# A change to a kernel

A Trainium2 kernel in Tile. Each change is traced through the code before it is run; then its result is given, and at the end why.

## The inputs

From the reference program:

~~~python
D_MODEL = 1024
BATCH = 1
SEQ = 2048
DEPTH = 1
DEC_BATCH = 8
DEC_SEQ = 4
PAST_LEN = 8192
PAGE_SIZE = 128
HEAD_DIM = 64
N_ATT_HEADS = 8
ATT_WIDTH = N_ATT_HEADS * HEAD_DIM
ATT_SCALE = HEAD_DIM ** -0.5
DILATED_GROUPS = ((128, 1), (512, 4), (2048, 16))
WINDOW_MAX = 2048
BAND_BLOCK = 128
ROPE_THETA = 10000.0
N_RET_HEADS = 4
RET_QK_DIM = 64
RET_V_DIM = 128
RET_QK_WIDTH = N_RET_HEADS * RET_QK_DIM
RET_V_WIDTH = N_RET_HEADS * RET_V_DIM
RET_CHUNK = 128
MIX_WIDTH = RET_V_WIDTH + ATT_WIDTH
IN_WIDTHS = (RET_QK_WIDTH, RET_QK_WIDTH, RET_V_WIDTH, RET_V_WIDTH, ATT_WIDTH, ATT_WIDTH, ATT_WIDTH)
IN_WIDTH = 2 * RET_QK_WIDTH + 2 * RET_V_WIDTH + 3 * ATT_WIDTH
D_FF = -(-8 * D_MODEL // (3 * 256)) * 256
N_MOD = 6
EPS = 1e-6
kernel_name = 'hymba_retention_dilated_attn_step'
_drawn_inputs = setup_inputs
def setup_inputs(seed: int = 0) -> dict:
    key = jax.random.key(seed)
    ks = jax.random.split(key, 18)
    buf = min(WINDOW_MAX, PAST_LEN)
    def nrm(k, shape, scale):
        return jax.random.normal(k, shape, jnp.float32) * scale
    return {
        'x_prompt': nrm(ks[0], (BATCH, SEQ, D_MODEL), 1.0),
        'x_sample': nrm(ks[1], (DEC_BATCH, DEC_SEQ, D_MODEL), 1.0),
        'cache_attn_k': nrm(ks[2], (DEPTH, DEC_BATCH, buf, N_ATT_HEADS, HEAD_DIM), 1.0),
        'cache_attn_v': nrm(ks[3], (DEPTH, DEC_BATCH, buf, N_ATT_HEADS, HEAD_DIM), 1.0),
        'state_ret': nrm(ks[4], (DEPTH, DEC_BATCH, N_RET_HEADS, RET_QK_DIM, RET_V_DIM), 1.0),
        'c_prompt': nrm(ks[5], (BATCH, D_MODEL), 1.0),
        'c_sample': nrm(ks[6], (DEC_BATCH, D_MODEL), 1.0),
        'w_ada': nrm(ks[7], (DEPTH, D_MODEL, N_MOD * D_MODEL), 0.5 * D_MODEL ** -0.5),
        'b_ada': nrm(ks[8], (DEPTH, N_MOD * D_MODEL), 0.02),
        'norm1_g': 1.0 + nrm(ks[9], (DEPTH, D_MODEL), 0.02),
        'w_in': nrm(ks[10], (DEPTH, D_MODEL, IN_WIDTH), D_MODEL ** -0.5),
        'w_out': nrm(ks[11], (DEPTH, MIX_WIDTH, D_MODEL), MIX_WIDTH ** -0.5),
        'norm2_g': 1.0 + nrm(ks[12], (DEPTH, D_MODEL), 0.02),
        'w_gate': nrm(ks[13], (DEPTH, D_MODEL, D_FF), D_MODEL ** -0.5),
        'w_up': nrm(ks[14], (DEPTH, D_MODEL, D_FF), D_MODEL ** -0.5),
        'w_down': nrm(ks[15], (DEPTH, D_FF, D_MODEL), D_FF ** -0.5),
        'final_g': 1.0 + nrm(ks[16], (D_MODEL,), 0.02),
    }
def setup_inputs(seed=0):
    import zlib
    import numpy as np
    out = dict(_drawn_inputs(seed))
    spreads = {}
    factors = {'cache_attn_k': 2.982, 'norm2_g': 8.0, 'final_g': 2.853}
    for name, (base, spread) in spreads.items():
        noise = np.random.default_rng([zlib.crc32(name.encode()), seed]).standard_normal(out[name].shape)
        drawn = base * np.exp(spread * noise) if base else spread * noise
        out[name] = jnp.asarray(drawn.astype(out[name].dtype))
    for name, factor in factors.items():
        out[name] = (out[name] * factor).astype(out[name].dtype)
    return out
~~~

## The kernel

This version passes the check below. Parts that the changes do not touch are left out, as marked.

~~~python
from contextlib import ExitStack
import concourse.bass as bass
import concourse.tile as tile
from concourse import mybir
from concourse._compat import with_exitstack
F32 = mybir.dt.float32
F32R = mybir.dt.float32r
AF = mybir.ActivationFunctionType
ALU = mybir.AluOpType
PSUM = bass.MemoryType.PSUM
DRAM = bass.MemoryType.DRAM
T, DM, NS, NB, NT4 = 2048, 1024, 32, 8, 4
HD, NAH, NRH, RV = 64, 8, 4, 128
# ... lines 14 to 19 left out
TP = (0, 4, 10)
# ... lines 21 to 24 left out
def _constants():
# ... lines 26 to 34 left out
    def rot(pos):
        out = np.zeros((len(pos), 2, 3, 2, 32), f)
        for i, fr in enumerate((rfreq, afreq)):
            ang = pos.astype(f)[:, None] * fr[None, :]
            co, si = np.cos(ang.astype(np.float64)).astype(f), np.sin(ang.astype(np.float64)).astype(f)
            for v, s in enumerate((f(1.0), f(0.125))):
# ... lines 41 to 84 left out
def hybrid_step(ctx: ExitStack, tc: tile.TileContext, i: dict, o: dict):
# ... lines 86 to 106 left out
        def pools(name, bufs, space=None):
# ... lines 108 to 119 left out
    d_v = dram.tile([T, NAH, 128], F32R, name="d_v")
# ... lines 121 to 125 left out
    d_B = [[dram.tile([128, 7, 4, n], F32R, name=f"d_B{p}{a}") for a in range(2)] for p, n in enumerate(NCH)]
    d_ff = [dram.tile([128, T + NS], F32, name=f"d_ff{f}") for f in range(NFF)]
    d_mx = [dram.tile([2, T], F32, name=f"d_mx{h}") for h in range(NAH)]
    d_den = [dram.tile([2, T], F32, name=f"d_den{h}") for h in range(NAH)]
    d_nm = [dram.tile([2, T], F32R, name=f"d_nm{h}") for h in range(NAH)]
# ... lines 131 to 145 left out
    def rotate(dst, src, tab, kind, tmp_pool, np_, name):
        t1 = tmp_pool.tile([np_, 512], F32, tag="rt1", name="rt1")
        t2 = tmp_pool.tile([np_, 512], F32, tag="rt2", name="rt2")
        if kind == 0:
# ... lines 150 to 155 left out
        else:
            s = 1 if kind == 1 else 0
# ... lines 158 to 168 left out
    def ada_put(seg, half, v):
        ks = slice(4 * half, 4 * half + 4)
        which = seg // 3
        if seg in (0, 3):
            dve.tensor_copy(modB[which][:, ks], v)
        else:
            g = ng[which][:, ks].rearrange("p (k o) -> p k o", o=1)
            dve.scalar_tensor_tensor(modA[which][:, ks], v, 1.0, g.to_broadcast([128, 4, 9]), ALU.add, ALU.mult)
    def phase_in(after):
        P, close_late = group("left")
# ... lines 179 to 183 left out
        P, close_weights = group("left")
        wh0 = P("whl0", 1)
        wraw = P("wraw", 3)
        P, close_early = group("left")
# ... lines 188 to 192 left out
        jk = P("jk", 1)
# ... lines 194 to 268 left out
        def ada_mm(x):
# ... lines 270 to 277 left out
            for y, a in enumerate(ahl):
# ... lines 279 to 309 left out
        def rest_mm(x):
# ... lines 311 to 318 left out
            if q == 2:
                b = B["b", n] = jk.tile([128, DM], F32, tag="j", name="ab")[0:9, 0:512]
# ... lines 321 to 338 left out
        def sumsq(x, key, np_):
            s3 = s3s[key] = sm.tile([128, 3], F32, tag="s3", name="s3")[0:np_]
            junk = jk.tile([128, DM], F32, tag="j", name="junk")[0:np_]
# ... lines 342 to 370 left out
        def norm_h(t, h, ks=slice(0, 8), eng=pool):
# ... lines 372 to 374 left out
            act.copy(hh[:, ks], h[:, ks])
            eng.tensor_tensor(hl[:, ks], h[:, ks], f32(hh[:, ks]), ALU.subtract)
# ... lines 377 to 405 left out
        def qk_T(t, which, hi, lo):
            for a, s in enumerate((hi, lo)):
# ... lines 408 to 421 left out
        def gemm(t, j, part=None, between=None):
            hi, lo = whls[j]
            hh, hl = hTs[t]
            ks = range(8)
            if part == 0:
                EARLY[t] = psz.tile([128, 512], F32, tag="z", name="z")
                ks = range(4)
            elif t in EARLY:
                part = 1
                ks = range(4, 8)
            ps = EARLY.pop(t) if part == 1 else EARLY[t] if part == 0 else psz.tile([128, 512], F32, tag="z", name="z")
            for k in ks:
# ... lines 434 to 437 left out
            for k in ks:
# ... lines 439 to 478 left out
        def sample_chunk(c, j):
            hi, lo = whls[j]
            ps = psz.tile([128, 512], F32, tag="z", name="zsps")
            for w_i, w in enumerate((hi, lo)):
# ... lines 483 to 504 left out
        for a in range(2):
            vst.append(one.tile([128, NAH, 128], F32R, name=f"vst{a}"))
# ... lines 507 to 519 left out
        at = {
            2: [(load_x, 1)],
            3: [(wl,)],
            4: [(norm_a, 0), (wl,), (load_bada, AO[3])],
            5: [(wl,)],
            6: [(norm_x, 0)],
# ... lines 526 to 533 left out
        for x in range(18):
# ... lines 535 to 541 left out
            if 0 <= n < 2:
                for y, f in enumerate((ada_T, ada_end)):
# ... lines 544 to 555 left out
            ada_T(3)
            ada_end(3)
            begin(0, 1)
        gemm(0, 0, 0, last)
        ws(dve)
        gemm(1, 0, 0)
        norm_x(2)
        norm_a(3)
        begin(1, 1)
        ws(dve)
        ws(dve)
        load_tab(0, 0)
        dma(rots, i["k_rots"])
        load_x(4)
        pend = []
        for j, (hf, c) in enumerate(jobs):
            final = j == len(jobs) - 1
            late = j >= len(jobs) - 2
            if final:
                close_weights()
            elif late:
                close_early()
            for s in range(8):
                t = hf * 8 + s
                if late:
                    next(after)
                load_next()
                tn, cn = (t + 1, c) if s < 7 else (jobs[j + 1][0] * 8, jobs[j + 1][1]) if not final else (0, 1)
                if cn in (0, 3, 4):
                    load_tab(tn, cn)
                m = {(0, 0): s + 2, (0, 4): s, (0, 5): s + 8}.get((hf, c))
                end = 8 if c == 0 else 16
                first = hf == 0 and c == 0
                nb = None
                if m is not None:
                    if m + 2 < end and (c != 4 or s >= 6):
                        norm_a(m + 2)
                    if m + 1 < end and (c != 4 or s >= 7):
                        norm_x(m + 1)
                    if m + 3 < end and (c != 4 or s >= 5):
                        load_x(m + 3)
                if first and s == 5:
                    load_xs()
                    sumsq(XS["x"], "s", NS)
                if first and s == 6:
                    xs_x()
                split_next(dve if c == 0 else None)
                if m is not None and m < end and c != 4 and j + s:
                    nb = norm_b(m)
                if first and s == 7:
                    xs_b()
                ps = gemm(t, j)
                if j + s == 0:
                    nb = norm_b(m)
                if late:
                    next(after)
                if hf == 0 and 1 <= j <= 4:
                    rest_T()
                    for x in range(32):
                        if x * 3 // 4 == 8 * j - 8 + s:
                            rest_mm(x)
                            rest_split(x + 2)
                            rest_load(x + 4)
                elif j == 0 and s == 7:
                    for x in range(2):
                        rest_load(x)
                        rest_split(x)
                        rest_load(x + 2)
                if nb:
                    norm_h(*nb)
                if len(pend) > 1 or pend and c == 5:
                    e = pend.pop(0)
                    (qk_T if len(e) > 2 else r_T)(*e)
                e = evac(t, c, ps)
                if e:
                    pend.append(e)
                tick()
            if hf == 0:
                sample_chunk(c, j)
            whls.pop(j)
        settle()
        close_late()
    def attention(after):
        LAG = 3
        EV = range(0, 20, 2)
        DV = [EV] + [(10, 12)] * 6 + [EV]
# ... lines 642 to 648 stand in the diff
        names = ("kst", "qhh", "qll", "k2")
        sets = [[ro.tile([128, T], F32R, name=f"{n}0") for n in names]]
        H = {}
        def load_qk(h):
            d = H[h] = {}
            ks, qh, ql, k2 = sets[h % 3]
            r = slice(h * 64, h * 64 + 64)
            for a in range(2):
                dma(ks[64 * a:64 * a + 64], d_qk[1][a][r, :])
                dma(qh[64 * a:64 * a + 64], d_qk[0][0][r, :])
            dma(ql[0:64], d_qk[0][1][r, :])
            if h > 2:
                dma(ql[64:66], d_z)
            dma(k2[0:64], d_qk[1][0][r, :])
            d.update(ks=ks, qh=qh, ql=ql, k2=k2, m=mp.tile([128, 48], F32, tag="m", name="m"))
        def load_v16(h):
            dma(v16[:, :, 0:128], d_v[:, h, :].rearrange("(p r) d -> p r d", r=16))
        def load_v(h):
            dma(v1s[h % 2][:, :, 0:128], d_v[:, h, :].rearrange("(b p) d -> p b d", p=128))
            for b in range(4):
                dma(v4s[h % 2][:, 4 * b:4 * b + 4, 0:128], d_v[512 * b:512 * b + 512, h, :].rearrange("(p r) d -> p r d", r=4))
        def unit(dil, b, r=0):
            if dil == 16:
                return 16, r, False, False, r, 32 + r
            if dil == 1:
                return 1, 128 * b, b > 0, b < 15, b, b
            return 4, 512 * b + r, b > 0, b < 3, 4 * b + r, 16 + 4 * b + r
        groups = [[unit(16, 0, 4 * g + r) for r in range(4)] for g in range(4)]
        for b in range(4):
            for j in range(2):
                groups.append([unit(4, b, 2 * j + e) for e in range(2)])
# ... lines 680 to 685 stand in the diff
            off = 0
            todo = []
            for step, t0, prev, _, _, mc in groups[gi]:
                n = 256 if prev else 128
                s = ps[:, off:off + n]
                off += n
# ... lines 692 to 700 stand in the diff
                                         op0=ALU.add, op1=ALU.max, accum_out=d["m"][:, mc:mc + 1])
        def stats1(h):
            d = H[h]
            m = d["m"]
            pt = pS.tile([128, 512], F32, tag="s", name="mT")
            pe.transpose(pt[0:16, 0:128], m[:, 0:16], ident)
            mt = mp.tile([16, 128], F32, tag="mt", name="mt")
            dve.tensor_copy(mt, pt[0:16, 0:128])
            d["mt"] = mt
        def stats1w(h):
            d = H[h]
            dma(d_mx[h][1].rearrange("(b p r) -> p b r", b=4, r=4), d["m"][:, 16:32].rearrange("p (b r) -> p b r", r=4))
            dma(d_mx[h][0].rearrange("(b p) -> b p", p=128), d["mt"])
        def stats1r(h):
            r = H[h]["r"] = mp.tile([128, 2, 16], F32, tag="r", name="mr")
            dma(r, d_mx[h].rearrange("s (p j) -> p s j", j=16))
        def stats2(h):
            d = H[h]
            r = d["r"]
            dve.tensor_tensor(r[:, 0], r[:, 0], r[:, 1], ALU.max)
            dve.tensor_tensor(r[:, 0], r[:, 0], d["m"][:, 32:48], ALU.max)
            n = mp.tile([128, 2, 16], F32R, tag="n", name="mn")
            dve.tensor_scalar(n[:, 0], r[:, 0], -1.0, None, ALU.mult)
            dve.scalar_tensor_tensor(n[:, 1], r[:, 0], -1.0, f32(n[:, 0]), ALU.mult, ALU.subtract)
            d["n"] = n
        def stats2w(h):
            dma(d_nm[h].rearrange("s (p j) -> p s j", j=16), H[h]["n"])
        def stats2r(h):
            dma(H[h]["ql"][64:66], d_nm[h])
        def weights(h, gi):
            d = H[h]
            ps = pB.tile([128, 512], F32, tag="b", name="aB")
            off = 0
            ns = [256 if u[3] else 128 for u in groups[gi]]
            mk = maskr
            if len(set(ns)) == 1:
                m_ = mk[:, 0:ns[0]].rearrange("p (o n) -> p o n", o=1).to_broadcast([128, len(ns), ns[0]])
                pe.matmul(ps[:, 0:sum(ns)].rearrange("p (o n) -> p o n", o=len(ns)), identr, m_, start=True, stop=False)
            else:
                pe.matmul(ps[:, 0:384], identr, mk, start=True, stop=False)
            for x, (step, t0, _, nxt, kt, _) in enumerate(groups[gi]):
                n = ns[x]
                s = ps[:, off:off + n]
                off += n
# ... lines 745 to 752 stand in the diff
            po, pi = p[:, 0:off], ps[:, 0:off]
            if groups[gi][0][0] == 1:
                po = po.rearrange("p (e r i) -> p e r i", r=4, i=32)
                pi = pi.rearrange("p (e i r) -> p e r i", r=4, i=32)
            act.activation(po, pi, AF.Exp)
            act.copy(hi[:, 0:off], p[:, 0:off])
            (dve if gi in DV[h] else pool).tensor_tensor(lo[:, 0:off], p[:, 0:off], f32(hi[:, 0:off]), ALU.subtract)
            return h, gi, hi, lo
        ACC = {}
        def values(h, gi, hi, lo):
            d = H[h]
            if gi == 0:
                d["y"] = yp.tile([66, T], F32, tag="y", name="y")
            bank = (gi - 4) // 4
            if gi < 4:
                ACC["d"] = pA.tile([128, 512], F32, tag="A", name="acc")
            todo = []
            off = 0
            for j, (step, t0, _, nxt, kt, _) in enumerate(groups[gi]):
                n = 256 if nxt else 128
                for e in range(n // 128):
                    q0 = t0 + 128 * step * e
                    cs = slice(off + 128 * e, off + 128 * e + 128)
                    if step == 16:
                        todo.append(("d", slice(128 * j, 128 * j + 128), step, kt, cs))
                    else:
                        todo.append((q0 // 512, q0 % 512 // (128 if step == 1 else 1), step, kt, cs))
                off += n
            for x, (b, oc, step, kt, cs) in enumerate(todo):
                v = {16: v16, 1: v1s[h % 2], 4: v4s[h % 2]}[step]
                if b not in ACC:
                    ACC[b] = pA.tile([128, 512], F32, tag="A", name="acc")
                    first = True
                else:
                    first = x == 0 and gi < 4
                left = [y for y in todo[x + 1:] if y[0] == b]
                last = not left and (b == "d" or (gi - 4) % 4 == 3 and b == bank)
                if step == 16:
                    o_ = ACC[b][:, oc]
                elif step == 4:
                    o_ = ACC[b][:, 128 * oc:128 * oc + 128]
                else:
                    o_ = ACC[b].rearrange("p (r w i) -> p w r i", r=4, w=4)[:, oc]
                ph, pl = hi[:, cs], lo[:, cs]
                if step == 1:
                    ph, pl = (a.rearrange("p (r i) -> p r i", r=4) for a in (ph, pl))
                pe.matmul(o_[0:66], v[:, kt, 64:130], ph, start=first, stop=False)
                pe.matmul(o_[0:64], v[:, kt, 0:64], ph, start=False, stop=False)
                pe.matmul(o_[0:66], v[:, kt, 64:130], pl, start=False, stop=last)
            if gi < 4:
                ov = d["y"].rearrange("p (u r) -> p r u", r=16)[:, 4 * gi:4 * gi + 4]
                act.copy(ov, ACC.pop("d")[0:66].rearrange("p (r u) -> p r u", r=4))
            elif (gi - 4) % 4 == 3:
                s = slice(512 * bank, 512 * bank + 512)
                y = d["y"][:, s].rearrange("p (i r) -> p r i", r=4)
                dve.tensor_tensor(y, ACC.pop(bank)[0:66].rearrange("p (r i) -> p r i", r=4), y, ALU.add)
                return h, bank
            return None
        def dq(h):
            return act if h == NAH - 1 else None
        def den1(h):
            dma(d_den[h][0:1, :], H[h]["y"][64:65, :], dq(h))
        def den1r(h):
            t = H[h]["dn"] = fin.tile([128, 16], F32, tag="dn", name="dn")
            dma(t, d_den[h][0].rearrange("(p n) -> p n", n=16), dq(h))
        def den2(h):
            t = H[h]["dn"]
            dve.reciprocal(t, t)
        def den2w(h):
            dma(d_den[h][1].rearrange("(p n) -> p n", n=16), H[h]["dn"], dq(h))
        def den2r(h):
            load_rb(h, 0)
            load_rb(h, 1)
        def load_rb(h, q):
            rb = H[h]["rb", q] = rbp.tile([64, 512], F32, tag="rb", name="rb")
            dma(rb, d_den[h][1:2, 512 * q:512 * q + 512].to_broadcast([64, 512]), dq(h))
        def finish(h, bank):
            s = slice(512 * bank, 512 * bank + 512)
            if bank < 2:
                load_rb(h, bank + 2)
            rb = H[h]["rb", bank]
            dve.tensor_tensor(rb, H[h]["y"][0:64, s], rb, ALU.mult)
            rb = H[h].pop(("rb", bank))
            if h == NAH - 1:
                dma(d_mix[h * 64:, s], rb, act)
            else:
                later(d_mix[h * 64:h * 64 + 64, s], rb)
            if bank == 3:
                H.pop(h)
        def ones(t):
            for x, v in ((3, 1.0), (2, 0.0)):
                dve.tensor_scalar(t[x][64:66], zero[64:66, 0:1].to_broadcast([2, T]), v, None, ALU.add)
        def add_set():
            P, close = group("right")
            closes.append(close)
            p = P("aset", 1)
            sets.append([p.tile([128, T], F32R, name=f"{n}{len(sets)}") for n in names])
            ones(sets[-1])
        closes = []
        dma(mask, i["k_mask"])
        junk = jk.tile([128, 512], F32, tag="j", name="junk")[:, 0:256]
        dma(junk, i["k_maskt"])
        load_qk(0)
        act.copy(maskr[:, 0:256], junk)
        act.copy(maskr[:, 256:384], f32(maskr[:, 0:128]))
# ... lines 858 to 863 stand in the diff
                yield
            for f in (stats1, stats1w, None, stats1r, None, stats2, stats2w, None, stats2r):
                if f:
                    f(h)
                yield
        WAIT = 7
        C1 = 25
        for _ in range(WAIT):
            yield
        calls = WAIT
        for _ in early(0):
            calls += 1
            if calls == 17:
                add_set()
                load_qk(1)
            yield
        ahead = early(1)
        while calls < 32:
            calls += 1
            if calls >= C1:
                next(ahead)
            yield
# ... lines 886 to 895 stand in the diff
        v1s = [lo1.tile([128, 16, 130], F32R, name=f"v1{a}") for a in range(2)]
        v4s = [lo1.tile([128, 16, 130], F32R, name=f"v4{a}") for a in range(2)]
        P, close_pb = group("right")
        pB = P("apB", 2, PSUM)
        closes.append(close_pb)
        for t in [v16] + v1s + v4s:
            pool.tensor_scalar(t[:, :, 128:130], zero[:, 0:32].rearrange("p (b d) -> p b d", d=2), 1.0, None, ALU.add)
# ... lines 903 to 908 stand in the diff
        AFTER_LAST = (0, 1, 2, 3, 4), 5
        last = NAH * NG + LAG - 1
        for n in range(last + 8):
            tick()
            h, s = divmod(n, NG)
            if 0 <= h < NAH:
                q.append(weights(h, s))
                if s == 0 and h + 2 < NAH:
                    load_qk(h + 2)
# ... lines 918 to 923 stand in the diff
                for x, f in enumerate((stats1, stats1w, None, stats1r, None, stats2, stats2w, None, stats2r)):
                    if f and sa == AN + x:
                        f(ha)
            for f in due.pop(n, []):
                f()
            if q and (len(q) > LAG or h == NAH):
                a = q.pop(0)
                f = values(*a)
                if f and f[1] == 3:
                    den, fin0 = AFTER_LAST if a[0] == NAH - 1 else AFTER
                    for x, g in zip(den, (den1, den1r, den2, den2w, den2r)):
                        if x:
                            due.setdefault(n + x, []).append(lambda h=a[0], g=g: g(h))
                        else:
                            g(a[0])
                    for b in range(4):
                        due.setdefault(n + fin0 + b // 2, []).append(lambda h=a[0], b=b: finish(h, b))
                if a[1] == 3 and a[0] + 1 < NAH:
                    load_v16(a[0] + 1)
                if a[1] == NG - 1 and a[0] + 2 < NAH:
                    load_v(a[0] + 2)
                if a[0] == 0 and a[1] == 4:
                    load_v(1)
            if n == NAH * NG - 1:
                while closes:
                    closes.pop()()
                close_right()
                next(after)
            if n == last:
                close_left()
            if n >= NAH * NG:
                next(after)
        settle()
        close_low()
    def mixing(after, R):
        P, close_right = group("right")
        one = P("mo", 1)
        zin = P("mz", 5)
        qkp = P("mqk", 5)
        wk = P("mw", 2)
        smr = P("ms", 4)
        P, close_banks = group("right")
        pR = P("mpR", 3, PSUM)
        pS = P("mpS", 2, PSUM)
        intra = one.tile([128, 4, 128], F32, name="intra")
        epx = one.tile([128, 4], F32, name="epx")
        qpad = [one.tile([128, 4, 128], F32, name=f"qpad{a}") for a in range(5)]
        xz = one.tile([128, 4], F32, name="xz")
        rs = one.tile([128, 2, 128], F32, name="rstate")
        S = {}
        def r0_(c):
            if c < 16:
                z = zin.tile([128, 1280], F32, tag="z", name="rz")
                kT = qkp.tile([128, 2, 128], F32, tag="kT", name="rkT")
                cs = slice(c * 128, c * 128 + 128)
                for e in range(2):
                    dma(qpad[c % 5][64 * e:64 * e + 64, e::2], d_rT[0:256, cs].rearrange("(k e d) n -> e d k n", e=2, d=64)[e])
                dma(kT, d_rT[256:512, cs].rearrange("(k p) n -> p k n", p=128))
                dma(z, d_r[cs, :])
                S[c] = {"z": z, "kT": kT}
        def r1(c):
            d = S[c]
            kz = d["kz"] = wk.tile([128, 256], F32, tag="kz", name="kz")
            pool.tensor_tensor(kz.rearrange("p (h d) -> p h d", d=64), d["z"][:, 0:256].rearrange("p (h d) -> p h d", d=64),
                               xz.rearrange("p (h o) -> p h o", o=1).to_broadcast([128, 4, 64]), ALU.mult)
        def r2(c):
            d = S[c]
            sc = pR.tile([128, 4, 128], F32, tag="r", name="rsc")
            for h in range(4):
                pe.matmul(sc[:, h], d["kT"][:, h // 2], qpad[c % 5][:, h], start=(h == 0), stop=(h == 3))
            ss = d["sc"] = wk.tile([128, 4, 128], F32, tag="sc", name="sc")
            dve.tensor_tensor(ss, sc, intra, ALU.mult)
        def r3(c):
            d = S[c]
            z = d["z"]
            op = pR.tile([128, 4, 128], F32, tag="r", name="rop")
            for h in range(4):
                pe.matmul(op[:, h], d["sc"][:, h], z[:, 256 + h * 128:384 + h * 128], start=(h == 0), stop=(c == 0 and h == 3))
                if c:
                    pe.matmul(op[:, h], qpad[c % 5][:, h], rs[:, h // 2, :], start=False, stop=(h == 3))
# ... lines 1004 to 1148 left out
        def scores(x):
# ... lines 1150 to 1160 left out
            for y, (h_, l_, ks, os) in enumerate(parts):
                for j in range(4):
                    q = qb[:, 512 * j + 64 * b:512 * j + 64 * b + 64]
                    for a, ka in enumerate((h_, l_)):
                        pe.matmul(ps[0:64, os], q, ka[:, j, ks], start=(n in (0, 4) and y == 0 and j == 0 and a == 0),
# ... lines 1166 to 1206 left out
        def values(x):
# ... lines 1208 to 1212 left out
            for a, v in enumerate(VH.pop(x)):
                pe.matmul(po[0:64], d["PT"][:, n, :], v, start=(n == 0 and a == 0), stop=False)
            if n == 6:
                for a, v in enumerate(VH.pop(("n", b))):
# ... lines 1217 to 1248 left out
        yield
# ... lines 1250 to 1270 left out
        P, close_sr = group("right")
# ... lines 1272 to 1285 left out
        for t in range(RPRE):
# ... lines 1287 to 1293 left out
            yield
        P, close_pd = group("left")
# ... lines 1296 to 1298 left out
        for s in range(-RLEAD, NP + VL + 2 + VD):
# ... lines 1300 to 1351 left out
            if s < 0:
                yield
# ... lines 1354 to 1364 left out
    def phase_out(R, ff):
        P, close_right = group("right")
# ... lines 1367 to 1372 left out
        P, close_w = group("right")
# ... lines 1374 to 1416 left out
        yield
        for k in range(8):
# ... lines 1419 to 1428 left out
            yield
        def stage1(t):
            pss = PSS[t] = [R["a"].tile([128, 512], F32, tag="a", name="oz") for _ in range(2)]
            for g in range(2):
                hi, lo = L.pop((t, g))
                for c in range(2):
# ... lines 1435 to 1440 left out
                    yield
        def stage1e(t):
# ... lines 1443 to 1447 left out
            for c, ps in enumerate(pss):
# ... lines 1449 to 1531 left out
        def sample1e():
            s3 = SM["s3"] = R["st"][3]
            for c, ps in enumerate(SM["ps"]):
# ... lines 1535 to 1552 left out
        def sample2():
# ... lines 1554 to 1567 left out
            for x, b in enumerate(src):
                act.copy(hi[:, x], b)
                dve.tensor_tensor(lo[:, x], b, f32(hi[:, x]), ALU.subtract)
            for a, b in enumerate((hi, lo)):
                OUT.append((d_B[2][a].rearrange("p x k n -> p (x k) n")[:, :, 384:400], b.rearrange("p x k n -> p (x k) n")))
        for x in range(R["idle"]):
            yield
        P, close_a = group("right")
# ... lines 1576 to 1578 left out
        yield
        for x, _ in enumerate(stage1(order[0])):
            if x < 2:
                split(2 + x)
            yield
# ... lines 1584 to 1586 left out
        for x in range(3):
# ... lines 1588 to 1590 left out
            yield
        next(st)
        Q2 = 2
        P, close_b = group("left")
# ... lines 1595 to 1600 left out
        P, close_B = group("left")
# ... lines 1602 to 1608 left out
        for n in range(1, 16):
            tick()
            put_out()
            if n > 1:
                for q, _ in enumerate(stage1(order[n])):
# ... lines 1614 to 1644 left out
    def phase_ff(R):
        NP_ = NFF // 2
        NG = 3 * NP_
        RAW, OPS = R["raw"], R["ops"]
        BO = {(0, x): t for x, t in enumerate(R["B"])}
        GR, GT = {}, {}
        SEQ = [1, 2, 3, 0, 4, 5, 6, 7]
        def g_load(q, x):
            if q < NG:
# ... lines 1654 to 1687 left out
        def b_load(p, x):
            if p < 3:
                if p:
                    BO[p, x] = BIG[(7 * p - 7 + x) % 8]
                for a, t in enumerate(BO[p, x]):
# ... lines 1693 to 1695 left out
        def build():
            s = built[0]
            built[0] += 1
            if s < 14 * NG:
                g_build(s)
            else:
                d_build(s - 14 * NG)
        g_load(0, 0)
        g_load(0, 2)
        yield
        g_load(0, 1)
        yield
        build()
        yield
        build()
        yield
        P, close_g0 = group("left")
# ... lines 1713 to 1719 left out
        yield
        while built[0] < LEAD:
            build()
        yield
# ... lines 1724 to 1744 left out
        def product(s):
# ... lines 1746 to 1764 left out
            else:
# ... lines 1766 to 1776 left out
                else:
                    sg = SG.pop(out)
                    def end():
# ... lines 1780 to 1782 left out
                        t0 = 128 * TP[p] + m * out[1]
                        later(d_ff[f][:, t0:t0 + m], sg[:, 0:m])
# ... lines 1785 to 1822 left out
        def d_build(s):
# ... lines 1824 to 1831 left out
            slot = SEQ[(14 * NG + idx) % 8] + 8 * (q % 2)
# ... lines 1833 to 1840 left out
        for s in range(14 * NG):
# ... lines 1842 to 1847 left out
            if s == 14 * (NG - 1):
# ... lines 1849 to 1855 left out
        P, close_down = group("right")
# ... lines 1857 to 1866 left out
        while built[0] < 14 * NG + 8:
# ... lines 1868 to 1873 left out
        def down(qs, t, c):
# ... lines 1875 to 1878 left out
            if t == 8:
                for y, (q, x) in enumerate(todo):
# ... lines 1881 to 1884 left out
            else:
                tt = slice(t % 4 * 128, t % 4 * 128 + 128)
                for y, (q, x) in enumerate(todo):
# ... lines 1888 to 1962 left out
        for n, t in enumerate(LAST):
# ... lines 1964 to 1976 left out
    def tail(R):
        ff = phase_ff(R)
        yield from phase_out(R, ff)
# ... lines 1980 to 1995 left out
def kernel(**inputs):
# ... lines 1997 to 2001 left out
    def give(key, a):
        a = np.ascontiguousarray(a)
        arrays[f"in_{key}"] = a
        ins[key] = nc.dram_tensor(f"in_{key}", a.shape, mybir.dt.from_np(a.dtype), kind="ExternalInput").ap()
# ... lines 2006 to 2009 left out
    for name, shape in _OUTS:
        outs[name] = nc.dram_tensor(f"out_{name}", shape, F32, kind="ExternalOutput").ap()
# ... lines 2012 to 2015 left out
~~~

## The check

Each version is built for the chip and then run in the instruction-level simulator with its race detector on. The run must end, and the outputs must be finite and agree with the reference within bounds. A version can fail by a data race, a semaphore race, a deadlock, NaN or inf, wrong values, a read of memory that it has not written, or a refusal by the build. The simulator fills memory that was never written with NaN and refuses most reads of bytes that still belong to an earlier tile. Tile gives a tile its slot at its first write; tiles of one tag take their slots in the order in which the code first writes them, while other ready work may be reordered; a deadlock over slots is found when the kernel is built. The race detector takes semaphore waits and drains, with what follows from them, as order. Queue order serves between TensorE's matmuls and transposes, except in the row-tile case below; on another engine it does not order a compute instruction's write after an earlier compute instruction's read, whatever the distance. It also counts as data races, when nothing orders them, two engines on one PSUM bank and 32-partition quadrant, reads included; two matmuls from different row tiles of one tiling mode into one bank and quadrant; and two Pool instructions in which different Q7 cores both read or both write the same 16 partitions, the cores being counted from each operand's start partition. A wait on an engine's compute instruction covers its earlier compute instructions. Most reads of SBUF or PSUM bytes last written under another tensor's name are refused, padding included.

## Change 1, to the kernel above

~~~diff
--- before.py
+++ after.py
@@ -642,7 +642,8 @@
         P, close_right = group("right")
         ro = P("ao", 1)
         mp = P("am", 2)
-        jk = P("aj", 2)
+        jk = P("aj", 1)
+        cqp = P("acq", 2)
         pS = P("apS", 3, PSUM)
         mask = ro.tile([128, 256], F32, name="mask")
         maskr = ro.tile([128, 384], F32R, name="maskr")
@@ -680,6 +681,14 @@
             for j in range(2):
                 groups.append([unit(1, 4 * b + 2 * j + e) for e in range(2)])
         NG = len(groups)
+        CP = {}
+        def copy16(kind, h, g):
+            pool_, names_ = (cqp, ("qh", "ql")) if kind == "q" else (ckp, ("ks", "k2"))
+            t = CP[kind, h, g] = pool_.tile([128, 2, 4, 128], F32R, tag="c" + kind, name="c" + kind)
+            for y, name in enumerate(names_):
+                n = 66 if y else 128
+                v = H[h][name][0:n].rearrange("p (i r) -> p r i", r=16)[:, 4 * g:4 * g + 4]
+                dve.tensor_copy(t[0:n, y], v)
         def row_max(h, gi):
             d = H[h]
             ps = pS.tile([128, 512], F32, tag="s", name="aS")
@@ -692,9 +701,15 @@
                 k0 = t0 - 128 * step if prev else t0
                 kc = slice(k0, k0 + (n - 1) * step + 1, step)
                 qc = slice(t0, t0 + 127 * step + 1, step)
-                pe.matmul(s, d["qh"][:, qc], d["ks"][:, kc], start=True, stop=False)
-                pe.matmul(s, d["ql"][0:66, qc], d["k2"][0:66, kc], start=False, stop=True)
+                q1, q2 = d["qh"][:, qc], d["ql"][0:66, qc]
+                if gi < 4:
+                    c = CP["q", h, gi]
+                    q1, q2 = c[:, 0, t0 % 4], c[0:66, 1, t0 % 4]
+                pe.matmul(s, q1, d["ks"][:, kc], start=True, stop=False)
+                pe.matmul(s, q2, d["k2"][0:66, kc], start=False, stop=True)
                 todo.append((s, n, mc, off))
+            if gi < 2:
+                copy16("q", h, gi + 2)
             junk = jk.tile([128, 512], F32, tag="j", name="junk")
             for s, n, mc, off in todo:
                 dve.tensor_tensor_reduce(out=junk[:, off - n:off], in0=s, in1=mask[:, 256 - n:256], scale=1.0, scalar=-3.0e38,
@@ -745,8 +760,16 @@
                 kc = slice(t0, t0 + 127 * step + 1, step)
                 q1, q2 = d["qh"], d["ql"][0:66]
                 q1, q2 = (a[:, t0:t0 + (n - 1) * step + 1:step] for a in (q1, q2))
-                pe.matmul(s, d["ks"][:, kc], q1, start=False, stop=False)
-                pe.matmul(s, d["k2"][0:66, kc], q2, start=False, stop=(x == len(ns) - 1))
+                k1, k2 = d["ks"][:, kc], d["k2"][0:66, kc]
+                if gi < 4:
+                    c = CP["k", h, gi]
+                    k1, k2 = c[:, 0, t0 % 4], c[0:66, 1, t0 % 4]
+                pe.matmul(s, k1, q1, start=False, stop=False)
+                pe.matmul(s, k2, q2, start=False, stop=(x == len(ns) - 1))
+            if gi < 2:
+                copy16("k", h, gi + 2)
+            if gi in (NG - 4, NG - 3) and h + 1 < NAH:
+                copy16("k", h + 1, gi + 4 - NG)
             p = pp.tile([128, 512], F32, tag="p", name="p")
             hi = ptp.tile([128, 512], F32R, tag="ph", name="ph")
             lo = ptp.tile([128, 512], F32R, tag="pl", name="pl")
@@ -858,6 +881,9 @@
         ones(sets[0])
         dma(d_z, sets[0][2][64:66])
         def early(h):
+            copy16("q", h, 0)
+            copy16("q", h, 1)
+            yield
             for x in range(10):
                 row_max(h, 2 * x)
                 row_max(h, 2 * x + 1)
@@ -886,10 +912,11 @@
         P, close_low = group("left")
         yp = P("ay", 2)
         fin = P("afin", 3)
-        rbp = P("arb", 4)
+        rbp = P("arb", 2)
         P, close_left = group("left")
         lo1 = P("alo", 1)
-        pp = P("ap", 3)
+        ckp = P("ack", 2)
+        pp = P("ap", 2)
         ptp = P("apt", 5)
         pA = P("apA", 3, PSUM)
         v16 = lo1.tile([128, 16, 130], F32R, name="v16")
@@ -903,6 +930,8 @@
         load_v16(0)
         load_v(0)
         add_set()
+        copy16("k", 0, 0)
+        copy16("k", 0, 1)
         A0, AN = -7, 16
         q, due = [], {}
         AFTER = (1, 3, 5, 6, 8), 10
@@ -918,6 +947,8 @@
             next(ahead, None)
             for ha in range(2, NAH):
                 sa = n - (ha - 1) * NG - A0
+                if sa in (-2, -1):
+                    copy16("q", ha, sa + 2)
                 if 0 <= sa < AN:
                     for gi in range(NG * sa // AN, NG * (sa + 1) // AN):
                         row_max(ha, gi)
~~~

### Trace

1. The diff, in order.
 - Pools: `jk` goes from 2 to 1 slot. A right-side pool `cqp` with 2 slots is added.
 - `copy16`: new. It gathers 4 residues of qh/ql or ks/k2 into a [128, 2, 4, 128] F32R tile, tags "cq" and "ck".
 - `row_max`: groups 0 to 3 take q from "cq"; groups 0 and 1 then copy groups 2 and 3.
 - `weights`: groups 0 to 3 take k from "ck". Copies follow at gi 0 and 1, and for head h+1 at gi NG-4 and NG-3.
 - `early`: two q copies and one more yield.
 - Left pools: `rbp` 4 to 2, `ckp` new with 2, `pp` 3 to 2.
 - Before the main loop: k copies (0,0) and (0,1). In the loop: q copies at sa -2 and -1.

2. Does the layout match the old slices? The source is `rearrange("p (i r) -> p r i", r=16)[:, 4 * g:4 * g + 4]`, so element (r, i) is token 16i + 4g + r. `groups[g]` holds `unit(16, 0, 4 * g + r)`, with t0 = 4g + r, and the old slice was `slice(t0, t0 + 127 * step + 1, step)` = t0 + 16i. For g=0, t0=3 the index `t0 % 4` is 3. For g=2, t0=9 it is 1 and the token is 8+1+16i. For g=3, t0=15 it is 3. All match. In `weights` each of these units has 128 keys. Operands are [128,128] and [66,128] on partitions from 0, as before.

3. Are all bytes that are read written? y=0 writes 128 partitions. y=1 writes `t[0:66, 1]`, and only `c[0:66, 1, ...]` is read. Source rows: qh and ks get both halves in `load_qk`, ql and k2 get rows 0:64, and rows 64:66 come from `ones` (0.0 for index 2, 1.0 for index 3). `ones(sets[0])` is printed before `early`. `add_set` fills the second set at call 17 just before `load_qk(1)`, and the third before the loop. The reads are closed by those lines.

4. Could a q copy catch -max in `ql[64:66]` instead of zero? `stats2r(h)` writes it after every row_max of h, and the last q copy of h is in row_max(h, 1). For h > 2 `load_qk` restores the rows with `dma(ql[64:66], d_z)`. That load of head ha is at n = 20(ha-2), and its copies come at n = 20(ha-1)-9, that is 11 steps later. Conversely `weights` still reads q from `d["qh"]`, `d["ql"]`, where -max must be present; only k comes from copies. The k2 rows 64:66 are constant 1.0. No stale statistic arises.

5. Slots of "cq", two of them. Order within a head: write 0, write 1, row_max 0 reads 0, write 2, row_max 1 reads 1, write 3, then reads 2 and 3. Every third write comes after the matmuls that free its slot. In the loop NG = 4 + 4·4 = 20. sa 0, 1 and 2 give gi 0, 1 and 2, and sa 3 gives 3 and 4. For ha=2, sa=-2 is n=11. Head 1's q copies lie in `ahead`'s items 1 and 2, already drawn before the loop. There is no interleaving of heads, so every dictionary key exists when read.

6. Does the copy form a cycle with PSUM? DVE copy gi+2 waits for the matmuls of gi, which need an "s" bank out of 3, freed by the DVE reduction of gi-3. That reduction is earlier in the code. No cycle.

7. Slots of "ck". Writes (0,0) and (0,1) come before the loop. weights 0 reads 0 then writes 2; weights 1 reads 1 then writes 3; 2 and 3 are read. gi=16 writes (h+1, 0) and gi=17 writes (h+1, 1), since gi+4-20 is 0 and 1. At n=16 head 1 was loaded at call 17; at n=36 head 2 was loaded at n=0. At h=7 the guard `h + 1 < NAH` stops it. `H[h+1]` is popped only in its own finish of bank 3.

8. Generator counts. `early` now has 1 + 10 + 9 = 20 yields. Calls run 8 to 27 for head 0, then 28 to 32 give five `next(ahead)`. The total stays 32, so `phase_in`'s 32 calls (two per s, two jobs) still match. `ahead` item 6 falls at n=0 and item 20, `stats2r(1)`, at n=14, before weights(1,0) at n=20. Item 17, `stats2(1)`, is at n=11. row_max(2,0) writes the third "m" at n=13 and needs head 0's slot, free long before.

9. `rbp` with two slots: does `finish` deadlock? `den2r` loads rb0 and rb1. `finish(h, 0)` issues `load_rb(h, bank + 2)` before `dve.tensor_tensor(rb, ..., rb, ALU.mult)` on rb0 and its store. rb2's first write therefore needs a slot whose last accesses stand later in the code. Those are the multiply (needs rb0 and y) and the store to d_mix (needs the multiply). Neither needs rb2, and ready work may pass the blocked load. rb3 waits on rb1's store likewise. rb0 and rb1 of the next head wait on the stores of rb2 and rb3, which need nothing of that head. `later` and `tick` are left out, but they only defer a store that does not depend on rb2. For head 7 loads and stores share the act queue; the store of rb0 is ready before the blocked load, so it can be placed first. No cycle is found; the cost is time.

10. `jk` with one slot: the mask DMA's junk is read by `act.copy(maskr[:, 0:256], junk)` before the first reduction, and later junks are written by DVE alone. `pp` with two: p is read by the act copy and the subtraction of the same call, which free it. Both close.

11. Is the DVE copy legal? One SBUF input and an SBUF output, start partition 0, fp32-sized elements, disjoint tiles. The Trainium skill's SBUF page asks for element alignment and partitions from dim 0, and the three-dimensional view keeps both. The operands carry F32R on the input without the `f32(...)` wrapper that other engine reads use, for example `act.copy(maskr[:, 256:384], f32(maskr[:, 0:128]))`. Would that be refused or alter values? The source was already stored as F32R, and the output is F32R as the matmul operands were, so a second rounding should leave it unchanged. The Trainium skill does not say whether the builder objects to such an input; this stays a small open risk.

12. Ordering with reloads: DVE now reads the sets that `load_qk(h + 2)` rewrites (set (h-1)%3). These are plain tile accesses, so a wait is generated. The copies in head h-1's `weights` at gi 16 and 17 read set h%3, which is reloaded only at n = 20(h+1). No aliasing view is used.

13. Space in the main loop, bytes per partition.
 - Right: mask 1024, maskr 1536, three sets 98304, mp 2·960 = 1920, junk 2048, cq 8192. Sum 113024.
 - Left: y 16384, dn 192, rb 4096, v tiles 5·8320 = 41600, ck 8192, p 4096, ph and pl 20480. Sum 95040.
 - Total 208064, against about 208 KiB from the Trainium skill's SBUF page. That leaves about 4,800 for the persistent tiles (ident, identr, zero, modA, modB and ng among them).
 Their lines are left out. ident and identr are 512 each if both are 128 wide; modA and modB at [128, 8, 9] are 288 each, four of them 1152. That is about 2.2 KB plus the others. It plausibly fits, but the total cannot be closed. The earlier overlap with phase_in grows by 6144 on the right and cannot be summed either.

14. Pool lifetimes: `close_right` runs at n=159, while row_max(7, ...) ends at n=120-7+15=128. `close_left` is at n=162, after the last ck read, which is weights(7,3) at n=143. `ckp` is a closure name first used after its assignment. All hold.

15. Weighing: no certain fault was found. The riskiest new access is the `load_rb` of bank 2 under two slots, closed by rb0's multiply and store needing nothing from rb2. Next are the q copy's rows 64:66, closed by `stats2r` coming last. The residual risks are space from unprinted pools and the unwrapped F32R input, both of which would be a build refusal. The forecast is a pass.

Verdict before the run: it passes the check (chance of passing: 77 in 100).

### Result

The version deadlocked.

~~~text
DeadlockException: Deadlock detected!
Tile rb_7320 (needed by I-7321, InstDMACopy from kernel.py::93) is waiting for a slot of tag 'rb' (without tag= or offset=, a tile's tag is its name) of pool 'arb26' (bufs=2); all of that tag's slots are held by rb_7258, rb_7260.
If the tiles on a line above must be live at the same time, raise bufs= for their tag or give some of them another tag.
  line 2043, in kernel: with tile.TileContext(nc) as tc:
~~~

## Trying a fix

Tag 'rb' of pool 'arb26' has bufs=2. The waiting tile rb_7320, first written by DMA I-7321, fits the third load of a head; the holders rb_7258 and rb_7260 fit the two from `den2r`. The change from `rbp = P("arb", 4)` to 2 sets this off. `finish(h, 0)` calls `load_rb(h, bank + 2)` before bank 0's multiply and store, and `later` hands the store out only afterwards. The load waits for that store, while the store stands behind the load, likely held there by queue order. Step 9 let the store pass. A repair can emit multiply and store before the load that reuses the slot. Moving the load alone would leave `later`'s store behind it; four slots would cost 4096 bytes per partition of the about 4,800 that step 13 leaves.

~~~diff
--- before.py
+++ after.py
@@ -852,13 +852,10 @@
         def finish(h, bank):
             s = slice(512 * bank, 512 * bank + 512)
-            if bank < 2:
-                load_rb(h, bank + 2)
             rb = H[h]["rb", bank]
             dve.tensor_tensor(rb, H[h]["y"][0:64, s], rb, ALU.mult)
             rb = H[h].pop(("rb", bank))
-            if h == NAH - 1:
-                dma(d_mix[h * 64:, s], rb, act)
-            else:
-                later(d_mix[h * 64:h * 64 + 64, s], rb)
+            dma(d_mix[h * 64:h * 64 + 64, s], rb, dq(h))
+            if bank < 2:
+                load_rb(h, bank + 2)
             if bank == 3:
                 H.pop(h)
~~~

Every access to banks 0 and 1 now precedes the load that takes its slot, on the default queue and on head 7's act queue alike. The next head's loads come after the stores of banks 2 and 3. The "cq", "ck", "p" and junk tiles already have their readers ahead of the reusing write. No bytes are added. What weighs against a pass is a second fault hidden by the deadlock: space from unprinted pools, or the unwrapped F32R copy input. Chance of passing: 77 in 100.

The patched version passed the check.

The run confirms that slots for banks 2 and 3 free up once multiply and store stand before the load; it was not run on a chip. The patch cures the fault for the check and keeps two slots. It gives up the load issued ahead of the multiply and, for heads 0 to 6, the deferral by `later`. That queue order held the store is a guess at left-out lines; whether replacing `later` was needed is not proven.

## Why change 1 failed

The rule that decides the case is the checker's: a tile takes its slot at its first write, and a deadlock over slots is found when the kernel is built. Before the change four slots covered the four banks of a head, so the early load in `finish` never had to wait for a store of the same head. Why the ordering did not place that store past the blocked load is in neither the message nor the printed lines.

On a chip. The build stops while the instructions are being ordered, so no program exists and nothing reaches a chip.

The trace in hindsight. Step 9 went wrong. It found the exact place and saw that rb2 needs a slot whose last accesses stand later in the code. It then closed the suspicion with "ready work may pass the blocked load". That turned "may be reordered" into a guarantee that the store of bank 0 would be placed first. It also took what `later` and `tick` do from lines that are left out. For head 7 it went further, calling that store "ready before the blocked load", although `load_rb` comes first in `finish` and the multiply and store follow it.

Counting live tiles would have shown the risk: two from `den2r`, a third requested before either is released, two slots.

Step 15 ranked this access as the riskiest yet forecast a pass. Its two residual risks did not materialise: the patched version keeps the unwrapped F32R input and, by the sums of step 13, the same 208064 bytes. Those sums recount correctly.

To carry over. When a change lowers `bufs` for a tag, count the tiles live at each first write in code order. If a new tile is written before the last access of every tile holding a slot, do not rely on permitted reordering to free one.
